# A change to a kernel

A Trainium2 kernel in Tile. Each change is traced through the code before it is run; then its result is given, and at the end why.

## The inputs

From the reference program:

~~~python
D_MODEL = 2048
BATCH = 1
SEQ = 512
DEPTH = 1
GRID_W = 64
R_HEADS = 16
R_HEAD_DIM = 64
R_WIDTH = R_HEADS * R_HEAD_DIM
DECAY_LORA = 64
ICLR_LORA = 64
A_Q_HEADS = 16
A_KV_HEADS = 4
A_HEAD_DIM = 64
A_GROUP = A_Q_HEADS // A_KV_HEADS
A_WIDTH = A_Q_HEADS * A_HEAD_DIM
A_KV_WIDTH = A_KV_HEADS * A_HEAD_DIM
AXIS_DIM = A_HEAD_DIM // 2
Q_BLOCK = 128
ROPE_THETA = 10000.0
N_BRANCHES = 2
NORM_EPS = 1e-6
GN_EPS = 64e-5
SHIFT_SIZES = (R_WIDTH, R_WIDTH, R_WIDTH, 2 * DECAY_LORA, 2 * ICLR_LORA)
SHIFT_WIDTH = 3 * R_WIDTH + 2 * DECAY_LORA + 2 * ICLR_LORA
REST_SIZES = (R_WIDTH, A_WIDTH, A_KV_WIDTH, A_KV_WIDTH, A_WIDTH, N_BRANCHES * D_MODEL)
D_IN = SHIFT_WIDTH + 2 * R_WIDTH // 2 * 1 + 2 * A_WIDTH + 2 * A_KV_WIDTH + N_BRANCHES * D_MODEL - R_WIDTH + R_WIDTH // 1 * 0
kernel_name = "hybrid_rwkv7_axial_gqa_gated_block"
_first_inputs = setup_inputs
_narrow_inputs = setup_inputs
~~~

The reference program's inputs, by name, type and shape:

~~~text
x: float32 [1, 512, 2048]
norm_g: float32 [1, 2048]
w_in: float32 [1, 2048, 11008]
shift_mu: float32 [1, 2, 3328]
w0: float32 [1, 2, 1024]
w_up: float32 [1, 2, 64, 1024]
a0: float32 [1, 2, 1024]
a_up: float32 [1, 2, 64, 1024]
k_k: float32 [1, 1024]
k_a: float32 [1, 1024]
r_k: float32 [1, 1024]
gn_w: float32 [1, 1024]
gn_b: float32 [1, 1024]
q_norm_g: float32 [1, 64]
k_norm_g: float32 [1, 64]
w_branch_rwkv: float32 [1, 1024, 2048]
w_branch_attn: float32 [1, 1024, 2048]
w_out: float32 [1, 2048, 2048]
final_norm_g: float32 [2048]
~~~

## The kernel

This version passes the check below.

~~~python
from contextlib import ExitStack, nullcontext
import numpy as np
import concourse.bass as bass
import concourse.tile as tile
from concourse import mybir
F32 = mybir.dt.float32
F32R = mybir.dt.float32r
AF = mybir.ActivationFunctionType
ALU = mybir.AluOpType
AX = mybir.AxisListType
PSUM = bass.MemoryType.PSUM
DRAM = bass.MemoryType.DRAM
T = 512
D = 2048
NKT = 16
C = 64
NC = T // C
NT = 8
NSTRIP = 86
HS = float(np.exp(-0.5))
NORM_EPS = 1e-6
GN_EPS = 64e-5
S_R, S_K, S_V, S_WD, S_AD, S_Z, S_Q, S_KA, S_VA, S_ZA, S_GR, S_GA = 0, 8, 16, 24, 25, 26, 34, 42, 44, 46, 54, 70
P_NG, P_MU0, P_MU1, P_W0, P_A0, P_KK, P_KA, P_RK, P_GW, P_GB, P_QG, P_KG = 0, 16, 42, 68, 84, 100, 108, 116, 124, 132, 140, 141
NPAR = 142
def constants():
    ident = np.eye(128, dtype=np.float32)
    s = np.arange(128)[:, None] % C
    t = np.arange(C)[None, :]
    mk = np.zeros((128, 2, 2, 2, C), np.float32)
    for d in range(2):
        strict = (t > s) if d == 0 else (t < s)
        incl = (t >= s) if d == 0 else (t <= s)
        mk[:, d, 0, 0], mk[:, d, 0, 1] = strict, incl
        mk[:, d, 1, 0], mk[:, d, 1, 1] = incl, strict
    reset = np.ones((128, T), np.float32)
    reset[:, ::C] = 0.0
    half = np.arange(128)[:, None] // C
    hs = (half == np.arange(2)[None, :]).astype(np.float32)
    blk = (half == np.arange(128)[None, :] // C).astype(np.float32)
    j = np.arange(32)[None, :]
    low = (np.arange(128)[:, None] % 32 > j).astype(np.float32)
    one = (np.arange(128)[:, None] % 32 == j).astype(np.float32)
    small = np.concatenate([ident, mk.reshape(128, 512), reset, hs, blk, low, one], axis=1)
    f32 = np.float32
    rows = T // 64
    row = np.repeat(np.arange(rows, dtype=f32), 64)
    col = np.tile(np.arange(64, dtype=f32), rows)
    freqs = (f32(10000.0) ** (-np.arange(0, 32, 2, dtype=f32) / f32(32))).astype(f32)
    ang = np.concatenate([row[:, None] * freqs, col[:, None] * freqs], axis=-1).astype(f32)
    cos, sin = np.cos(ang).astype(f32).T, np.sin(ang).astype(f32).T
    ch = (np.arange(128) % 64) // 2
    sign = np.where(np.arange(128) % 2 == 0, -1.0, 1.0).astype(f32)[:, None]
    rope = np.concatenate([cos[ch], sin[ch] * sign], axis=1)
    return np.ascontiguousarray(small), np.ascontiguousarray(rope)
K_ID, K_MK, K_RST, K_HS, K_BLK, K_LOW, K_ONE = 0, 128, 640, 1152, 1154, 1282, 1314
NCON = 1346
def layout(inputs):
    a = {n: np.asarray(v) for n, v in inputs.items()}
    cols = lambda v: v.reshape(-1, 128).T
    rep = lambda v: np.concatenate([v, v]).reshape(128, 1)
    mu = a["shift_mu"][0]
    par = np.concatenate([
        cols(a["norm_g"][0]), cols(mu[0]), cols(mu[1]),
        cols(a["w0"][0]), cols(a["a0"][0]),
        cols(a["k_k"][0]), cols(a["k_a"][0]), cols(a["r_k"][0]),
        cols(a["gn_w"][0]), cols(a["gn_b"][0]),
        rep(a["q_norm_g"][0]), rep(a["k_norm_g"][0])], axis=1)
    up = np.concatenate([a["w_up"][0], a["a_up"][0]])
    up = np.concatenate([up, up], axis=1)
    up = up.reshape(4, 128, NT, 128).transpose(2, 1, 0, 3)
    strips = lambda w, n: w.reshape(w.shape[0] // 128, 128, n, 128).transpose(2, 1, 0, 3)
    con, rope = constants()
    out = dict(
        x=a["x"][0], par=par, up=up,
        w_in=strips(a["w_in"][0], NSTRIP),
        wbr=strips(a["w_branch_rwkv"][0], 16),
        wba=strips(a["w_branch_attn"][0], 16),
        wo=a["w_out"][0].reshape(16, 128, 4, 512).transpose(2, 1, 0, 3),
        fg=np.broadcast_to(a["final_norm_g"][None], (128, D)),
        con=con, rope=rope)
    return {n: np.ascontiguousarray(v) for n, v in out.items()}
class Weave:
    UNIT = 650
    def __init__(self, dense):
        self.t = 0
        self.dense = dense
        self.tasks = []
        self.flags = {}
        self.seq = 0
    def flag(self, name, lag=0):
        self.flags[name] = self.t + lag
    def has(self, name):
        return name in self.flags and self.flags[name] <= self.t
    def add(self, prio, gen):
        self.tasks.append([prio, self.seq, self.t, None, gen])
        self.seq += 1
    def run(self, keep=False):
        while self.tasks or (not keep and not self.dense.empty()):
            ready = [k for k in self.tasks if k[2] <= self.t and (k[3] is None or self.has(k[3]))]
            if ready:
                k = min(ready)
                try:
                    cost, wait, need = next(k[4])
                    self.t += cost
                    k[2], k[3] = self.t + wait, need
                except StopIteration:
                    self.tasks.remove(k)
            elif self.dense.step(self):
                self.t += self.UNIT
            else:
                times = [k[2] for k in self.tasks if k[3] is None or k[3] in self.flags]
                times += [self.flags[k[3]] for k in self.tasks if k[3] in self.flags]
                times = [v for v in times if v > self.t]
                assert times, "stuck"
                self.t = min(times)
class Dense:
    AHEAD = 3
    def __init__(self, load, mult):
        self.load, self.mult = load, mult
        self.strips = []
        self.queue = []
        self.pending = None
    def add(self, spec, need=None):
        self.strips.append((need, spec))
    def empty(self):
        return not (self.strips or self.queue or self.pending)
    def _feed(self, weave):
        while len(self.queue) < self.AHEAD:
            if self.pending is None:
                for j, (need, spec) in enumerate(self.strips):
                    if need is None or weave.has(need):
                        del self.strips[j]
                        self.pending = [spec, 0]
                        if "pre" in spec:
                            spec["pre"]()
                        break
                else:
                    return
            spec, q = self.pending
            self.queue.append([spec, q, self.load(spec, q), 0])
            self.pending = [spec, q + 1] if q + 1 < spec["nq"] else None
    def step(self, weave):
        self._feed(weave)
        if not self.queue:
            return False
        part = self.queue[0]
        spec, q, w, j = part
        self.mult(spec, q, w, j)
        part[3] += 1
        if part[3] == 4:
            self.queue.pop(0)
            if q + 1 == spec["nq"]:
                spec["done"](spec["acc"])
                if "flag" in spec:
                    weave.flag(spec["flag"], 3000)
        return True
OPT = dict(manual=True, tls=True, sub="dve")
def context(nc):
    return tile.TileContext(nc, schedule_with_timeline_sim=OPT["tls"])
def emit(nc, tc, A, out, dbg=None):
    with (tc.manual_schedule(engines={mybir.EngineType.PE}) if OPT["manual"] else nullcontext()):
        emit_all(nc, tc, A, out, dbg)
def emit_all(nc, tc, A, out, dbg):
    ve, ac, po, pe, sp = nc.vector, nc.scalar, nc.gpsimd, nc.tensor, nc.sync
    def f(ap):
        return ap.bitcast(F32)
    def tap(name, ap):
        if dbg is not None and name in dbg:
            sp.dma_start(out=dbg[name], in_=ap)
    top = ExitStack()
    cp = top.enter_context(tc.tile_pool(name="cp", bufs=1))
    big = top.enter_context(tc.tile_pool(name="big", bufs=1))
    wp = top.enter_context(tc.tile_pool(name="wp", bufs=2))
    ps = top.enter_context(tc.tile_pool(name="ps", bufs=2, space=PSUM))
    dr = top.enter_context(tc.tile_pool(name="dr", bufs=1, space=DRAM))
    con = cp.tile([128, NCON], F32, name="con")
    par = cp.tile([128, NPAR], F32, name="par")
    ident = con[:, K_ID:K_ID + 128]
    mk = con[:, K_MK:K_MK + 512].rearrange("p (d e t) -> p d e t", d=2, e=2)
    rst = con[:, K_RST:K_RST + T]
    hs2 = con[:, K_HS:K_HS + 2]
    blk = cp.tile([128, 128], F32R, name="blk")
    der = cp.tile([128, 66], F32, name="der")
    mhalf = cp.tile([128, 16], F32, name="mhalf")
    c0 = der[:, 0:26]
    oka = der[:, 26:34]
    wah = der[:, 34:66]
    pc = lambda i: par[:, i:i + 1]
    ch = lambda ap: ap.rearrange("p (c t) -> p c t", t=C)
    lo_, hi_ = slice(0, 64), slice(64, 128)
    def rsqrt(dst, src, n):
        po.tensor_tensor(out=dst, in0=src, in1=mhalf[:, :n], op=ALU.pow)
    def split(dst_hi, dst_lo, src, eng=None):
        ac.copy(dst_hi, src)
        (eng or ve).tensor_tensor(out=dst_lo, in0=src, in1=f(dst_hi), op=ALU.subtract)
    fsp = dr.tile([NSTRIP - S_Z, 128, T], F32, name="fsp")
    osp = dr.tile([NT, 128, T], F32, name="osp")
    tsp = dr.tile([NT, 128, 4, T], F32, name="tsp")
    hh = big.tile([128, NKT, T], F32R, name="hh", tag="hi")
    hl = big.tile([128, NKT, T], F32R, name="hl", tag="lo")
    def load(spec, q):
        raw = wp.tile([128, 4, 128], F32, tag="raw", name="raw", bufs=4)
        sp.dma_start(out=raw, in_=spec["src"][:, q * 4:(q + 1) * 4, :])
        wh = wp.tile([128, 4, 128], F32R, tag="wh", name="wh", bufs=3)
        wl = wp.tile([128, 4, 128], F32R, tag="wl", name="wl", bufs=3)
        split(wh, wl, raw)
        return wh, wl
    def mult(spec, q, w, j):
        kt = q * 4 + j
        if kt == 0:
            spec["acc"] = ps.tile([128, T], F32, tag="acc", name="acc", bufs=2)
        acc, (xh, xl) = spec["acc"], spec["x"]
        last = kt == spec["nq"] * 4 - 1
        pe.matmul(acc, lhsT=w[0][:, j, :], rhs=xh[:, kt, :], start=(kt == 0), stop=False)
        pe.matmul(acc, lhsT=w[0][:, j, :], rhs=xl[:, kt, :], start=False, stop=False)
        pe.matmul(acc, lhsT=w[1][:, j, :], rhs=xh[:, kt, :], start=False, stop=last)
    dense = Dense(load, mult)
    W = Weave(dense)
    def strip(s, done, need=None, flag=None):
        spec = dict(src=A["w_in"][s], nq=4, x=(hh, hl), done=done)
        if flag:
            spec["flag"] = flag
        dense.add(spec, need)
    def shifted(acc, s, dst):
        ac.activation(dst, acc, AF.Copy, scale=c0[:, s:s + 1])
        ve.scalar_tensor_tensor(out=dst[:, 1:T], in0=acc[:, 0:T - 1], scalar=pc(P_MU0 + s), in1=dst[:, 1:T], op0=ALU.mult, op1=ALU.add)
        ve.scalar_tensor_tensor(out=dst[:, 0:T - 1], in0=acc[:, 1:T], scalar=pc(P_MU1 + s), in1=dst[:, 0:T - 1], op0=ALU.mult, op1=ALU.add)
    with tc.tile_pool(name="xp", bufs=1) as xp, tc.tile_pool(name="xps", bufs=3, space=PSUM) as xps:
        xt = []
        for tt in range(4):
            t_ = xp.tile([128, D], F32, name=f"x{tt}")
            sp.dma_start(out=t_, in_=A["x"][tt * 128:(tt + 1) * 128, :])
            xt.append(t_)
            if tt == 0:
                ac.dma_start(out=con, in_=A["con"])
                ac.dma_start(out=par, in_=A["par"])
        po.memset(mhalf, -0.5)
        ac.copy(blk, con[:, K_BLK:K_BLK + 128])
        ve.tensor_tensor(out=c0, in0=par[:, P_MU0:P_MU0 + 26], in1=par[:, P_MU1:P_MU1 + 26], op=ALU.add)
        ve.tensor_scalar(out=c0, in0=c0, scalar1=-1.0, scalar2=1.0, op0=ALU.mult, op1=ALU.add)
        ve.tensor_scalar(out=oka, in0=par[:, P_KA:P_KA + 8], scalar1=-1.0, scalar2=1.0, op0=ALU.mult, op1=ALU.add)
        ve.tensor_scalar(out=wah, in0=par[:, P_W0:P_W0 + 32], scalar1=0.5, scalar2=None, op0=ALU.mult)
        for tt in range(4):
            sq = xp.tile([128, D], F32, name="xsq", tag="xsq", bufs=1)
            ss = xp.tile([128, 2], F32, name=f"ss{tt}")
            ac.activation(sq, xt[tt], AF.Square, accum_out=ss[:, 0:1])
            ve.tensor_scalar(out=ss[:, 0:1], in0=ss[:, 0:1], scalar1=1.0 / D, scalar2=NORM_EPS, op0=ALU.mult, op1=ALU.add)
            rsqrt(ss[:, 1:2], ss[:, 0:1], 1)
            ve.tensor_scalar(out=xt[tt], in0=xt[tt], scalar1=ss[:, 1:2], scalar2=None, op0=ALU.mult)
        for kt in range(NKT):
            pt = xps.tile([128, T], F32, name="xT", tag="xT")
            for tt in range(4):
                pe.transpose(pt[:, tt * 128:(tt + 1) * 128], xt[tt][:, kt * 128:(kt + 1) * 128], ident)
            ac.activation(hh[:, kt, :], pt, AF.Copy, scale=pc(P_NG + kt))
            ve.scalar_tensor_tensor(out=hl[:, kt, :], in0=pt, scalar=pc(P_NG + kt), in1=f(hh[:, kt, :]), op0=ALU.mult, op1=ALU.subtract)
    ra = ExitStack()
    rw = ra.enter_context(tc.tile_pool(name="rw", bufs=1))
    pr_ = ra.enter_context(tc.tile_pool(name="psr", bufs=3, space=PSUM))
    def g_tile(nm):
        return pr_.tile([128, T], F32, tag="g", name=nm, bufs=3)
    def c_tile(nm):
        return pr_.tile([128, T], F32, tag="c", name=nm, bufs=3)
    AL = rw.tile([128, 2, NC, 2, 128], F32, name="AL")
    L2 = rw.tile([128, 2, NC, 2, 128], F32, name="L2")
    XP = rw.tile([128, 2, NC, 128], F32, name="XP")
    LQ = rw.tile([128, NC, 128], F32, name="LQ")
    po.memset(L2, 0.0)
    po.memset(XP, 0.0)
    po.memset(LQ, 0.0)
    L2b = L2.rearrange("p d c e (h t) -> p d c (e h) t", h=2)
    def temp(nm, dt=F32):
        return rw.tile([128, T], dt, name=nm, tag="e", bufs=4)
    st = rw.tile([128, 4, T], F32R, name="st", tag="bko")
    def lowrank_in(base, s):
        def done(acc):
            y = temp("lw")
            shifted(acc, s, y)
            if base == 0:
                ac.activation(y, y, AF.Tanh)
            for d in range(2):
                a0, b0 = (0, 64) if d == 0 else (64, 0)
                ac.copy(st[a0:a0 + 64, base + d], y[a0:a0 + 64])
                ve.tensor_tensor(out=st[b0:b0 + 64, base + d], in0=y[a0:a0 + 64], in1=f(st[a0:a0 + 64, base + d]), op=ALU.subtract)
        return done
    def lowrank():
        yield 0, 0, "ad"
        for i in range(NT):
            ur = rw.tile([128, 4, 128], F32, name="ur", tag="e", bufs=4)
            uh = rw.tile([128, 4, 128], F32R, name="uh", tag="e", bufs=4)
            ul = rw.tile([128, 4, 128], F32R, name="ul", tag="e", bufs=4)
            ac.dma_start(out=ur, in_=A["up"][i])
            split(uh, ul, ur)
            yield 0, 3000, None
            for j in range(4):
                pw = g_tile("pw")
                pe.matmul(pw, lhsT=uh[:, j, :], rhs=st[:, j], start=True, stop=False)
                pe.matmul(pw, lhsT=ul[:, j, :], rhs=st[:, j], start=False, stop=True)
                col = j * 8 + i
                la = temp("la0")
                ac.activation(la, pw, AF.Tanh, scale=0.5, bias=wah[:, col:col + 1])
                ac.dma_start(out=tsp[i, :, j], in_=la)
                yield 432, 600, None
            W.flag(f"low{i}", 3000)
        W.flag("low")
    rkv = {}
    def shift_strip(nm, i, s):
        def done(acc):
            dst = rw.tile([128, T], F32, name=nm, tag=nm)
            rkv[nm, i] = dst
            shifted(acc, s, dst)
        strip(s, done, need=None if i == 0 else f"B{i - 1}", flag=f"{nm}{i}")
    def filler(s):
        def done(acc):
            tg = wp.tile([128, T], F32, tag="tg", name="tg", bufs=2)
            if S_Q <= s < S_ZA:
                ac.copy(tg, acc)
            else:
                ac.activation(tg, acc, AF.Tanh, scale=0.5)
                if s < S_GR:
                    ve.scalar_tensor_tensor(out=tg, in0=tg, scalar=1.0, in1=acc, op0=ALU.add, op1=ALU.mult)
            ac.dma_start(out=fsp[s - S_Z], in_=tg)
        strip(s, done)
    fact = {}
    def stage_a(i):
        for nm in ("k", "r", "v"):
            yield 0, 0, f"{nm}{i}"
        yield 0, 0, f"low{i}"
        if i:
            yield 0, 0, f"B{i - 1}"
        k, r = rkv["k", i], rkv["r", i]
        la = rw.tile([128, 4, T], F32, name="la")
        sp.dma_start(out=la, in_=tsp[i])
        kk = rw.tile([128, T], F32, name="kk")
        sq = temp("sq")
        ac.activation(sq, k, AF.Square, scale=pc(P_KK + i))
        ac.activation(kk, k, AF.Copy, scale=pc(P_KK + i))
        yield 0, 1500, None
        pss = g_tile("pss")
        for tt in range(4):
            pe.matmul(pss[:, 2 * tt:2 * tt + 2], lhsT=sq[:, tt * 128:(tt + 1) * 128], rhs=hs2, start=True, stop=True)
        rs = rw.tile([128, 16], F32, name="rs")
        ve.tensor_scalar(out=rs[:, 0:8], in0=pss[:, 0:8], scalar1=1e-24, scalar2=None, op0=ALU.max)
        rsqrt(rs[:, 8:16], rs[:, 0:8], 8)
        rb = temp("rb").rearrange("p (t h c) -> p t h c", t=4, h=2)
        ve.tensor_copy(rb, rs[:, 8:16].rearrange("p (t h) -> p t h", h=2).unsqueeze(3).to_broadcast([128, 4, 2, C]))
        ve.tensor_scalar(out=la, in0=la, scalar1=0.5, scalar2=0.5, op0=ALU.mult, op1=ALU.add)
        yield 250, 4500, None
        prb = g_tile("prb")
        for tt in range(4):
            pe.transpose(prb[:, tt * 128:(tt + 1) * 128], rb[:, tt].rearrange("p h c -> p (h c)"), ident)
        ve.tensor_tensor(out=kk, in0=kk, in1=prb, op=ALU.mult)
        ks = rw.tile([128, T], F32, name="ks", bufs=2)
        dirs = []
        for d in range(2):
            sg, a = la[:, d], la[:, 2 + d]
            cs = rw.tile([128, T], F32, name=f"cs{d}")
            ve.tensor_tensor_scan(cs, rst, sg, 0.0, ALU.mult, ALU.add)
            if d == 0:
                po.tensor_tensor(out=sg, in0=cs, in1=sg, op=ALU.subtract)
                ci, ce = cs, sg
            else:
                ve.tensor_tensor(out=ch(cs), in0=ch(cs)[:, :, C - 1:C].to_broadcast([128, NC, C]), in1=ch(cs), op=ALU.subtract)
                po.tensor_tensor(out=sg, in0=cs, in1=sg, op=ALU.add)
                ci, ce = sg, cs
            ke = rw.tile([128, T], F32, name=f"ke{d}")
            ve.tensor_scalar(out=ke, in0=a, scalar1=pc(P_KA + i), scalar2=oka[:, i:i + 1], op0=ALU.mult, op1=ALU.add)
            po.tensor_tensor(out=ke, in0=ke, in1=k, op=ALU.mult)
            po.tensor_tensor(out=a, in0=a, in1=kk, op=ALU.mult)
            dirs.append((ci, ce, a, ke))
        po.tensor_tensor(out=ks, in0=dirs[0][3], in1=dirs[1][3], op=ALU.add)
        ve.scalar_tensor_tensor(out=ks, in0=r, scalar=pc(P_RK + i), in1=ks, op0=ALU.mult, op1=ALU.mult)
        fact[i] = (kk, ks, dirs)
        W.flag(f"A{i}", 6000)
        yield 428, 0, None
    def tile_task(i):
        yield 0, 0, f"A{i}"
        yield 0, 0, f"D{i - 1}" if i else "low"
        r, v = rkv["r", i], rkv["v", i]
        kk, ks, dirs = fact[i]
        BK = rw.tile([128, 2, NC, 128], F32, name="BK", tag="bko")
        PC = rw.tile([128, 2, NC], F32, name="PC")
        for d in range(2):
            ci, ce, b, ke = dirs[d]
            e = temp("e1")
            ac.activation(e, ce, AF.Exp, scale=-HS)
            for h0, eo, sl in ((0, 0, 0), (64, 1, 1)):
                ve.scalar_tensor_tensor(out=AL[h0:h0 + 64, d, :, eo, sl * C:(sl + 1) * C], in0=ch(kk)[h0:h0 + 64], scalar=-1.0,
                                        in1=ch(e)[h0:h0 + 64], op0=ALU.mult, op1=ALU.mult)
            e = temp("e2")
            ac.activation(e, ci, AF.Exp, scale=-HS)
            for h0, eo, sl in ((0, 0, 1), (64, 1, 0)):
                po.tensor_tensor(out=AL[h0:h0 + 64, d, :, eo, sl * C:(sl + 1) * C], in0=ch(r)[h0:h0 + 64], in1=ch(e)[h0:h0 + 64], op=ALU.mult)
            po.tensor_scalar(out=PC[:, d, :].unsqueeze(2), in0=ch(e)[:, :, C - 1:C] if d == 0 else ch(e)[:, :, 0:1],
                             scalar1=1.0, scalar2=0.0, op0=ALU.mult, op1=ALU.add)
            e = temp("e3")
            ac.activation(e, ci, AF.Exp, scale=HS)
            for src, s0 in ((b, 0), (ke, 1)):
                for h0 in (0, 64):
                    sl = s0 if h0 == 0 else 1 - s0
                    ve.tensor_tensor(out=BK[h0:h0 + 64, d, :, sl * C:(sl + 1) * C], in0=ch(src)[h0:h0 + 64], in1=ch(e)[h0:h0 + 64], op=ALU.mult)
        ch_, cl_ = temp("ch_", F32R), temp("cl_", F32R)
        split(ch_, cl_, ks, po)
        pv = g_tile("pv")
        for j in range(4):
            pe.transpose(pv[:, j * 128:(j + 1) * 128], v[:, j * 128:(j + 1) * 128], ident)
        VT = rw.tile([128, 4, 128], F32, name="VT")
        ac.copy(VT, pv.rearrange("p (j c) -> p j c", j=4))
        yield 428, 7500, None
        LB = rw.tile([128, 2, NC, C], F32, name="LB", tag="lb")
        for c in range(0, NC, 2):
            two = slice(c, c + 2)
            lr = []
            for eo in range(2):
                h0 = 64 * eo
                p_ = g_tile("lr").rearrange("p (d c t) -> p d c t", d=2, c=2)
                for d in range(2):
                    for j in range(2):
                        pe.matmul(p_[:, d, j, :], lhsT=BK[h0:h0 + 64, d, c + j, :], rhs=AL[h0:h0 + 64, d, c + j, eo, :], start=True, stop=True)
                lr.append(p_)
            m2 = lambda rows, eo, c0_, c1_: mk[rows, :, eo, c0_:c1_].unsqueeze(2).to_broadcast([64, 2, 2, c1_ - c0_])
            ac.copy(LB[lo_, :, two, :], lr[0][lo_, :, :, 0:C])
            ve.tensor_tensor(out=AL[hi_, :, two, 0, :], in0=lr[0][hi_], in1=m2(hi_, 0, 0, 128), op=ALU.mult)
            ve.tensor_tensor(out=L2[lo_, :, two, 0, C:128], in0=lr[0][lo_, :, :, C:128], in1=m2(lo_, 0, C, 128), op=ALU.mult)
            ac.copy(LB[hi_, :, two, :], lr[1][hi_, :, :, C:128])
            ve.tensor_tensor(out=AL[lo_, :, two, 1, :], in0=lr[1][lo_], in1=m2(lo_, 1, 0, 128), op=ALU.mult)
            ve.tensor_tensor(out=L2[hi_, :, two, 1, 0:C], in0=lr[1][hi_, :, :, 0:C], in1=m2(hi_, 1, 0, C), op=ALU.mult)
            yield 1720, 1000, None
        FT = rw.tile([128, 2, NC, 32], F32, name="FT")
        din = dr.tile([64, 32, 32], F32, name="din", bufs=2)
        dout = dr.tile([64, 32, 32], F32, name="dout", bufs=2)
        for q in range(4):
            b0 = (q % 2) * 32
            rows = slice(q * 32, q * 32 + 32)
            ve.transpose(FT[rows, 0], LB[rows, 0, :, b0:b0 + 32])
            ve.tensor_copy(FT[rows, 1], LB[rows, 1, :, b0:b0 + 32])
            sp.dma_start(out=din[q * 16:q * 16 + 16].rearrange("c s t -> s c t"), in_=FT[rows].rearrange("s d c t -> s (d c) t"))
        B = rw.tile([64, 32, 32], F32, name="B")
        sp.dma_start(out=B, in_=din)
        for q in range(4):
            rows = slice(q * 32, q * 32 + 32)
            ob, e0 = 32 - (q % 2) * 32, (q // 2) * 64
            ve.tensor_copy(LQ[rows, :, e0 + ob:e0 + ob + 32], LB[rows, q % 2, :, ob:ob + 32])
        tm = rw.tile([64, 256], F32, name="tm")
        se = ve if OPT["sub"] == "dve" else po
        for s in range(1, 31):
            n = 31 - s
            tv = tm[:, :n * s].rearrange("p (a b) -> p a b", b=s)
            se.tensor_tensor(out=tv, in0=B[:, s + 1:32, s:s + 1].to_broadcast([64, n, s]), in1=B[:, s:s + 1, 0:s].to_broadcast([64, n, s]), op=ALU.mult)
            se.tensor_tensor(out=B[:, s + 1:32, 0:s], in0=B[:, s + 1:32, 0:s], in1=tv, op=ALU.add)
        sp.dma_start(out=dout, in_=B)
        RR = rw.tile([128, 2, 2, NC, 32], F32, name="RR", tag="lb")
        Rs, RT = RR[:, 0], RR[:, 1]
        for q in range(4):
            rows = slice(q * 32, q * 32 + 32)
            sp.dma_start(out=Rs[rows].rearrange("s d c t -> s (d c) t"), in_=dout[q * 16:q * 16 + 16].rearrange("c s t -> s c t"))
        wide = lambda ap: ap.unsqueeze(1).to_broadcast([128, 2 * NC, 32])
        Rf = Rs.rearrange("p d c t -> p (d c) t")
        ve.tensor_tensor(out=Rf, in0=Rf, in1=wide(con[:, K_LOW:K_LOW + 32]), op=ALU.mult)
        ve.tensor_tensor(out=Rf, in0=Rf, in1=wide(con[:, K_ONE:K_ONE + 32]), op=ALU.add)
        ve.transpose(RT.rearrange("p d c t -> p (d c t)"), Rs.rearrange("p d c t -> p (d c t)"))
        XA = rw.tile([128, NC, 32], F32, name="XA")
        XB = rw.tile([128, NC, 32], F32, name="XB")
        X, XT = (Rs, RT), (RT, Rs)
        for q in range(4):
            rows = slice(q * 32, q * 32 + 32)
            ve.tensor_copy(XA[rows], X[q % 2][rows, q % 2])
        for q in range(4):
            rows = slice(q * 32, q * 32 + 32)
            ve.tensor_copy(XB[rows], XT[1 - q % 2][rows, 1 - q % 2])
            for d in range(2):
                ac.copy(XP[rows, d, :, q * 32:(q + 1) * 32], XT[d][rows, d])
        for d in range(2):
            for g in range(2):
                tb = g_tile("tb").rearrange("p (c h t) -> p c h t", c=4, h=2)
                for j in range(4):
                    pe.transpose(tb[:, j].rearrange("p h t -> p (h t)"), BK[:, d, 4 * g + j, :], ident)
                ac.copy(L2b[:, d, 4 * g:4 * g + 4, 0:4:3, :], tb)
                yield 428, 700, None
        pcf = g_tile("pcf")
        pe.matmul(pcf, lhsT=blk, rhs=ch_, start=True, stop=False)
        pe.matmul(pcf, lhsT=blk, rhs=cl_, start=False, stop=True)
        ve.tensor_tensor(out=ks, in0=pcf, in1=v, op=ALU.mult)
        W.flag(f"B{i}")
        yield 432, OPT.get("subwait", 34000), None
        pq = g_tile("pq").rearrange("p (c t) -> p c t", t=32)
        for c in range(NC):
            pe.matmul(pq[:, c, :], lhsT=LQ[:, c, :], rhs=XA[:, c, :], start=True, stop=True)
        for q in range(4):
            rows = slice(q * 32, q * 32 + 32)
            o0 = (q // 2) * 64 + 32 - (q % 2) * 32
            ac.copy(LQ[rows, :, o0:o0 + 32], pq[rows, 0:NC, :])
        yield 450, 1700, None
        px = g_tile("px").rearrange("p (c t) -> p c t", t=32)
        for c in range(NC):
            pe.matmul(px[:, c, :], lhsT=LQ[:, c, :], rhs=XB[:, c, :], start=True, stop=True)
        for q in range(4):
            rows = slice(q * 32, q * 32 + 32)
            o0 = (q // 2) * 64 + 32 - (q % 2) * 32
            ac.copy(XP[rows, q % 2, :, o0:o0 + 32], px[rows, 0:NC, :])
        yield 450, 0, None
        O = rw.tile([128, 2, 2 * NC, C], F32, name="O", tag="bko")
        SV = None
        for n in range(NC):
            cc = (n, NC - 1 - n)
            both = slice(n, 2 * NC - n, 2 * NC - 1 - 2 * n)
            if SV is None:
                SV = rw.tile([128, 2, 2, 2, C], F32, name="SV", bufs=2)
                po.memset(SV[0:64, :, 0, 0, :], 0.0)
                po.memset(SV[64:128, :, 1, 0, :], 0.0)
            for d in range(2):
                rv = (cc[d] % 2) * 64
                for eo, v0 in ((0, 64), (1, 0)):
                    src = VT[rv:rv + 64, cc[d] // 2, eo * C:(eo + 1) * C]
                    po.tensor_scalar(out=SV[v0:v0 + 64, d, eo], in0=src.unsqueeze(1).to_broadcast([64, 2, C]),
                                     scalar1=1.0, scalar2=0.0, op0=ALU.mult, op1=ALU.add)
            pa = c_tile("pa").rearrange("p (d e x) -> p d e x", d=2, e=4)
            for d in range(2):
                for eo in range(2):
                    pe.matmul(pa[:, d, eo, :], lhsT=AL[:, d, cc[d], eo, :], rhs=SV[:, d, eo, 0, :], start=True, stop=True)
            a0s = rw.tile([128, 2, C], F32, name="a0s", bufs=2)
            ac.copy(a0s[0:64], pa[0:64, :, 0, :])
            ac.copy(a0s[64:128], pa[64:128, :, 1, :])
            ac.copy(O[64:128, 0, both, :], pa[64:128, :, 0, :])
            ac.copy(O[0:64, 0, both, :], pa[0:64, :, 1, :])
            sd = rw.tile([128, 2, 2, C], F32, name="sd", bufs=2)
            if n < NC - 1:
                for d in range(2):
                    for eo in range(2):
                        h = slice(64 * eo, 64 * eo + 64)
                        po.tensor_scalar(out=sd[h, d, eo, :], in0=SV[h, d, eo, 0, :], scalar1=PC[h, d, cc[d]:cc[d] + 1], scalar2=0.0, op0=ALU.mult, op1=ALU.add)
            yield 450, 500, None
            pu = c_tile("pu").rearrange("p (d x) -> p d x", d=8)
            for d in range(2):
                pe.matmul(pu[:, d, :], lhsT=XP[:, d, cc[d], :], rhs=a0s[:, d, :], start=True, stop=True)
            ac.copy(SV[0:64, :, 0, 1, :], pu[0:64, 0:2, :])
            ac.copy(SV[64:128, :, 1, 1, :], pu[64:128, 0:2, :])
            yield 225, 500, None
            px2 = c_tile("px2").rearrange("p (d e x) -> p d e x", d=2, e=4)
            for d in range(2):
                for eo in range(2):
                    pe.matmul(px2[:, d, eo, :], lhsT=L2[:, d, cc[d], eo, :], rhs=SV[:, d, eo, 1, :], start=True, stop=True)
            if n < NC - 1:
                SN = rw.tile([128, 2, 2, 2, C], F32, name="SV", bufs=2)
                for d in range(2):
                    for eo in range(2):
                        h = slice(64 * eo, 64 * eo + 64)
                        ve.scalar_tensor_tensor(out=SN[h, d, eo, 0, :], in0=px2[h, d, eo, :], scalar=PC[h, d, cc[d]:cc[d] + 1], in1=sd[h, d, eo, :], op0=ALU.mult, op1=ALU.add)
                SV = SN
            ac.copy(O[64:128, 1, both, :], px2[64:128, :, 0, :])
            ac.copy(O[0:64, 1, both, :], px2[0:64, :, 1, :])
            if n < NC - 1:
                yield 450, 950, None
        ve.tensor_tensor(out=O[:, 0], in0=O[:, 0], in1=O[:, 1], op=ALU.add)
        ow = ch(temp("ow"))
        ve.tensor_tensor(out=ow, in0=O[:, 0, 0:NC, :], in1=O[:, 0, NC:2 * NC, :], op=ALU.add)
        W.flag(f"D{i}")
        W.add(2, stage_e(i, ow, ks))
        yield 450, 0, None
    def stage_e(i, ow, ks):
        s8 = rw.tile([128, 32], F32, name="s8")
        ve.tensor_reduce(out=s8[:, 0:8], in_=ow, axis=AX.X, op=ALU.add)
        ve.tensor_scalar(out=s8[:, 8:16], in0=s8[:, 0:8], scalar1=-1.0 / C, scalar2=None, op0=ALU.mult)
        ve.tensor_tensor(out=ow, in0=ow, in1=s8[:, 8:16].unsqueeze(2).to_broadcast([128, NC, C]), op=ALU.add)
        os_ = ch(temp("os_"))
        ac.activation(os_, ow, AF.Square)
        ve.tensor_reduce(out=s8[:, 16:24], in_=os_, axis=AX.X, op=ALU.add)
        ve.tensor_scalar(out=s8[:, 16:24], in0=s8[:, 16:24], scalar1=1.0 / C, scalar2=GN_EPS, op0=ALU.mult, op1=ALU.add)
        rsqrt(s8[:, 24:32], s8[:, 16:24], 8)
        ve.tensor_tensor(out=ow, in0=ow, in1=s8[:, 24:32].unsqueeze(2).to_broadcast([128, NC, C]), op=ALU.mult)
        gc = temp("gc")
        yield 0, 8500, None
        for g in range(2):
            pg = g_tile("pg").rearrange("p (c e t) -> p c e t", c=4, e=2)
            for j in range(4):
                pe.transpose(pg[0:64, j].rearrange("p e t -> p (e t)"), ow[:, 4 * g + j, :], ident)
            for eo, h0 in ((1, 0), (0, 64)):
                ac.copy(ch(gc)[h0:h0 + 64, 4 * g:4 * g + 4, :], pg[0:64, :, eo, :])
            yield 428, 0, None
        sz = rw.tile([128, T], F32, name="sz", tag="sz")
        sp.dma_start(out=sz, in_=fsp[i])
        ve.scalar_tensor_tensor(out=gc, in0=gc, scalar=pc(P_GW + i), in1=ks, op0=ALU.mult, op1=ALU.add)
        ve.scalar_tensor_tensor(out=gc, in0=gc, scalar=pc(P_GB + i), in1=sz, op0=ALU.add, op1=ALU.mult)
        po.dma_start(out=osp[i], in_=gc)
        tap(f"og{i}", gc)
    strip(S_WD, lowrank_in(0, S_WD), flag="wd")
    strip(S_AD, lowrank_in(2, S_AD), flag="ad")
    for i in range(NT):
        for nm, s in (("k", S_K), ("r", S_R), ("v", S_V)):
            shift_strip(nm, i, s + i)
    for s in [S_Z + j for j in range(8)] + [S_KA, S_KA + 1, S_VA, S_VA + 1] + [S_Q + j for j in range(8)] + [S_ZA + j for j in range(8)] + [S_GR + j for j in range(32)]:
        filler(s)
    W.add(4, lowrank())
    for i in range(NT):
        W.add(3, stage_a(i))
        W.add(0, tile_task(i))
    W.run(keep=True)
    ra.close()
    oap = top.enter_context(tc.tile_pool(name="oap", bufs=1))
    oah = oap.tile([128, NT, T], F32R, name="oah")
    oal = oap.tile([128, NT, T], F32R, name="oal")
    aa = ExitStack()
    at = aa.enter_context(tc.tile_pool(name="at", bufs=1))
    pa_ = aa.enter_context(tc.tile_pool(name="psa", bufs=2, space=PSUM))
    rope = at.tile([128, 2, T], F32, name="rope")
    sp.dma_start(out=rope, in_=A["rope"].rearrange("p (u t) -> p u t", u=2))
    KH = at.tile([128, 4, T], F32R, name="KH")
    KL = at.tile([128, 4, T], F32R, name="KL")
    VS = at.tile([128, 4, 4, 2, C], F32R, name="VS")
    swap = [j ^ 1 for j in range(32)]
    def p_tile(nm, tag):
        return pa_.tile([128, T], F32, tag=tag, name=nm, bufs=2)
    def reload(s):
        t_ = at.tile([128, T], F32, name="re", tag="re", bufs=4)
        sp.dma_start(out=t_, in_=fsp[s - S_Z])
        return t_
    def head_square(x):
        sq = at.tile([128, T], F32, name="hsq", tag="hsq", bufs=2)
        ac.activation(sq, x, AF.Square)
        return sq
    def head_rsqrt(sq, nm):
        pss = p_tile("hss", "pt")
        for tt in range(4):
            pe.matmul(pss[:, 2 * tt:2 * tt + 2], lhsT=sq[:, tt * 128:(tt + 1) * 128], rhs=hs2, start=True, stop=True)
        rs = at.tile([128, 16], F32, name=nm, bufs=2)
        ve.tensor_scalar(out=rs[:, 0:8], in0=pss[:, 0:8], scalar1=1.0 / C, scalar2=NORM_EPS, op0=ALU.mult, op1=ALU.add)
        rsqrt(rs[:, 8:16], rs[:, 0:8], 8)
        return rs[:, 8:16]
    def rotate(x):
        sw = at.tile([128, T], F32, name="sw", tag="sw", bufs=2)
        ve.stream_shuffle(sw, x, swap)
        po.tensor_tensor(out=sw, in0=sw, in1=rope[:, 1], op=ALU.mult)
        ve.tensor_tensor(out=x, in0=x, in1=rope[:, 0], op=ALU.mult)
        ve.tensor_tensor(out=x, in0=x, in1=sw, op=ALU.add)
    def k_task(j):
        acc = reload(S_KA + j)
        sq = head_square(acc)
        kx = at.tile([128, T], F32, name="kx", tag="qx", bufs=2)
        ac.activation(kx, acc, AF.Copy, scale=pc(P_KG))
        yield 0, 3500, None
        rs = head_rsqrt(sq, "krs")
        rb = at.tile([128, 4, 2, C], F32, name="krb", tag="hsq", bufs=2)
        ve.tensor_copy(rb, rs.rearrange("p (t h) -> p t h", h=2).unsqueeze(3).to_broadcast([128, 4, 2, C]))
        yield 250, 4000, None
        prb = p_tile("kprb", "pt")
        for tt in range(4):
            pe.transpose(prb[:, tt * 128:(tt + 1) * 128], rb[:, tt].rearrange("p h c -> p (h c)"), ident)
        ve.tensor_tensor(out=kx, in0=kx, in1=prb, op=ALU.mult)
        rotate(kx)
        for e in range(2):
            h, n, m = 2 * j + e, slice(64 * e, 64 * e + 64), slice(64 - 64 * e, 128 - 64 * e)
            ac.copy(KH[n, h], kx[n])
            ac.copy(KH[m, h], kx[n])
            ve.tensor_tensor(out=KL[n, h], in0=kx[n], in1=f(KH[n, h]), op=ALU.subtract)
            ve.tensor_tensor(out=KL[m, h], in0=kx[n], in1=f(KH[n, h]), op=ALU.subtract)
        W.flag(f"K{j}", 6000)
        yield 428, 0, None
    def v_task(j):
        vx = reload(S_VA + j)
        yield 0, 3500, None
        pv = p_tile("avT", "pt")
        for kt in range(4):
            pe.transpose(pv[:, kt * 128:(kt + 1) * 128], vx[:, kt * 128:(kt + 1) * 128], ident)
        pv = pv.rearrange("p (k h c) -> p h k c", k=4, h=2)
        for e in range(2):
            ac.copy(VS[:, 2 * j + e, :, 0, :], pv[:, e])
            ve.tensor_tensor(out=VS[:, 2 * j + e, :, 1, :], in0=pv[:, e], in1=f(VS[:, 2 * j + e, :, 0, :]), op=ALU.subtract)
        yield 428, 0, None
    Qs, heads = {}, {}
    def q_task(i):
        yield 0, 0, f"U{8 * (i - 1) - 1}" if i >= 2 else "KV"
        acc = reload(S_Q + i)
        sq = head_square(acc)
        qx = at.tile([128, T], F32, name="qx", tag="qx", bufs=2)
        ac.activation(qx, acc, AF.Copy, scale=pc(P_QG))
        rotate(qx)
        QQ = []
        for e in range(2):
            n, m = slice(64 * e, 64 * e + 64), slice(64 - 64 * e, 128 - 64 * e)
            Q = at.tile([128, T], F32R, name="Q", bufs=4)
            ac.copy(Q[n], qx[n])
            ve.tensor_tensor(out=Q[m], in0=qx[n], in1=f(Q[n]), op=ALU.subtract)
            QQ.append(Q)
        yield 0, 3500, None
        rs = head_rsqrt(sq, "qrs")
        qs = at.tile([128, 16], F32, name="qs", bufs=2)
        ve.tensor_scalar(out=qs[:, 0:8], in0=rs, scalar1=C ** -0.5, scalar2=None, op0=ALU.mult)
        ve.tensor_scalar(out=qs[:, 8:16], in0=rs, scalar1=-(C ** -0.5), scalar2=None, op0=ALU.mult)
        Qs[i] = (QQ, qs, at.tile([128, T], F32, name="oa", bufs=2))
        W.flag(f"Q{i}", 5000)
        yield 250, 0, None
    def unit(u):
        i, e, tt = u // 8, u // 4 % 2, u % 4
        kv = (2 * i + e) // 4
        yield 0, 0, f"Q{i}"
        yield 0, 0, f"K{kv // 2}"
        if u >= 3:
            yield 0, 0, f"U{u - 3}"
        QQ, qs, oa = Qs[i]
        Q = QQ[e]
        n = slice(64 * e, 64 * e + 64)
        tok = slice(tt * 128, (tt + 1) * 128)
        sc = p_tile("sc", "sc")
        pe.matmul(sc, lhsT=Q[:, tok], rhs=KH[:, kv], start=True, stop=False)
        pe.matmul(sc, lhsT=Q[:, tok], rhs=KL[:, kv], start=False, stop=True)
        st_ = at.tile([128, 4], F32, name="st_", bufs=4)
        ve.tensor_reduce(out=st_[:, 0:1], in_=sc, axis=AX.X, op=ALU.max)
        ve.tensor_tensor(out=st_[:, 1:2], in0=st_[:, 0:1], in1=qs[:, 8 + 2 * tt + e:9 + 2 * tt + e], op=ALU.mult)
        pr = at.tile([128, T], F32, name="pr", bufs=3)
        ac.activation(pr, sc, AF.Exp, scale=qs[:, 2 * tt + e:2 * tt + e + 1], bias=st_[:, 1:2], accum_out=st_[:, 2:3])
        ve.reciprocal(st_[:, 3:4], st_[:, 2:3])
        ve.tensor_scalar(out=pr, in0=pr, scalar1=st_[:, 3:4], scalar2=None, op0=ALU.mult)
        yield 432, 2600, None
        pt = p_tile("pT", "pt")
        for kt in range(4):
            pe.transpose(pt[:, kt * 128:(kt + 1) * 128], pr[:, kt * 128:(kt + 1) * 128], ident)
        ph = at.tile([128, T], F32R, name="ph", bufs=2)
        pl = at.tile([128, T], F32R, name="pl", bufs=2)
        split(ph, pl, pt)
        yield 428, 1300, None
        if tt == 0:
            heads[i, e] = p_tile("po", "po")
        pout = heads[i, e]
        for w_, p_ in ((0, ph), (1, pl)):
            for kt in range(4):
                pe.matmul(pout[:, tok], lhsT=VS[:, kv, kt].rearrange("p u c -> p (u c)"), rhs=p_[:, kt * 128:(kt + 1) * 128],
                          start=(w_ == 0 and kt == 0), stop=(w_ == 1 and kt == 3))
        if tt == 3:
            ov = at.tile([64, T], F32, name="ov", bufs=1)
            ac.copy(ov, pout[64:128])
            ve.tensor_tensor(out=oa[n], in0=pout[0:64], in1=ov, op=ALU.add)
            if e == 1:
                sz = reload(S_ZA + i)
                po.tensor_tensor(out=oa, in0=oa, in1=sz, op=ALU.mult)
                split(oah[:, i], oal[:, i], oa)
                tap(f"oa{i}", oa)
                if i == NT - 1:
                    W.flag("oa", 6000)
        W.flag(f"U{u}")
        yield 432, 0, None
    def kv_task():
        for j in range(2):
            yield from k_task(j)
            yield from v_task(j)
        W.flag("KV")
    W.add(0, kv_task())
    for i in range(NT):
        W.add(3, q_task(i))
    for u in range(64):
        W.add(10 + u, unit(u))
    W.run(keep=True)
    aa.close()
    br = aa.enter_context(tc.tile_pool(name="br", bufs=1))
    oq = br.tile([128, 2 * NT, T], F32R, name="oq")
    sa = br.tile([128, NKT, T], F32, name="sa")
    for i in range(NT):
        og = br.tile([128, T], F32, name="og", bufs=2)
        po.dma_start(out=og, in_=osp[i])
        split(oq[:, i], oq[:, NT + i], og, po)
    mm, gates = [], {}
    def share(d, src, x, s, last):
        def pre():
            t_ = br.tile([128, T], F32, name="tgm", bufs=3)
            po.dma_start(out=t_, in_=fsp[s - S_Z + d])
            gates[s, d] = t_
        def done(acc):
            tg = gates[s, d]
            if last and not mm:
                mm.append(big.tile([128, NKT, T], F32R, name="mh", tag="hi"))
                mm.append(big.tile([128, NKT, T], F32R, name="ml", tag="lo"))
            if not last:
                ve.scalar_tensor_tensor(out=sa[:, d], in0=tg, scalar=1.0, in1=acc, op0=ALU.add, op1=ALU.mult)
            else:
                ve.scalar_tensor_tensor(out=tg, in0=tg, scalar=1.0, in1=acc, op0=ALU.add, op1=ALU.mult)
                po.tensor_tensor(out=tg, in0=tg, in1=sa[:, d], op=ALU.add)
                split(mm[0][:, d], mm[1][:, d], tg)
                tap(f"m{d}", tg)
        dense.add(dict(src=src[d], nq=2, x=x, done=done, pre=pre))
    for d in range(NKT):
        share(d, A["wba"], (oah, oal), S_GA, False)
    for d in range(NKT):
        share(d, A["wbr"], (oq[:, 0:NT], oq[:, NT:2 * NT]), S_GR, True)
    W.run()
    aa.close()
    mh, ml = mm
    with tc.tile_pool(name="fo", bufs=1) as fo, tc.tile_pool(name="psf", bufs=6, space=PSUM) as pf:
        fg = fo.tile([128, D], F32, name="fg")
        sp.dma_start(out=fg, in_=A["fg"])
        res = [fo.tile([128, D], F32, name=f"res{tt}") for tt in range(4)]
        sqs = fo.tile([128, 4, 8], F32, name="sqs")
        for tt in range(4):
            sp.dma_start(out=res[tt], in_=A["x"][tt * 128:(tt + 1) * 128, :])
        for e in range(4):
            new = lambda: pf.tile([128, T], F32, tag="of", name="of", bufs=6)
            old = lambda: ps.tile([128, T], F32, tag="acc", name="acc", bufs=2)
            accs = [new(), new(), new(), new()] if e % 2 == 0 else [new(), new(), old(), old()]
            for dt in range(NKT):
                raw = wp.tile([128, 4, 128], F32, name="raw", tag="raw", bufs=4)
                rawf = raw.rearrange("p a b -> p (a b)")
                sp.dma_start(out=rawf, in_=A["wo"][e, :, dt, :])
                wh = wp.tile([128, 4, 128], F32R, tag="wh", name="wh", bufs=3)
                wl = wp.tile([128, 4, 128], F32R, tag="wl", name="wl", bufs=3)
                split(wh, wl, raw)
                whf, wlf = wh.rearrange("p a b -> p (a b)"), wl.rearrange("p a b -> p (a b)")
                for tt in range(4):
                    tok = slice(tt * 128, (tt + 1) * 128)
                    pe.matmul(accs[tt], lhsT=mh[:, dt, tok], rhs=whf, start=(dt == 0), stop=False)
                    pe.matmul(accs[tt], lhsT=mh[:, dt, tok], rhs=wlf, start=False, stop=False)
                    pe.matmul(accs[tt], lhsT=ml[:, dt, tok], rhs=whf, start=False, stop=(dt == NKT - 1))
            for tt in range(4):
                part = res[tt][:, e * 512:(e + 1) * 512]
                ve.scalar_tensor_tensor(out=part, in0=accs[tt], scalar=0.25, in1=part, op0=ALU.mult, op1=ALU.add)
                jk = fo.tile([128, T], F32, name="junk", bufs=2)
                ac.activation(jk, part, AF.Square, accum_out=sqs[:, tt, e:e + 1])
        for tt in range(4):
            s_ = sqs[:, tt]
            ve.tensor_reduce(out=s_[:, 4:5], in_=s_[:, 0:4], axis=AX.X, op=ALU.add)
            ve.tensor_scalar(out=s_[:, 5:6], in0=s_[:, 4:5], scalar1=1.0 / D, scalar2=NORM_EPS, op0=ALU.mult, op1=ALU.add)
            rsqrt(s_[:, 6:7], s_[:, 5:6], 1)
            ve.scalar_tensor_tensor(out=res[tt], in0=res[tt], scalar=s_[:, 6:7], in1=fg, op0=ALU.mult, op1=ALU.mult)
            sp.dma_start(out=out[tt * 128:(tt + 1) * 128, :], in_=res[tt])
    top.close()
def kernel(**inputs):
    import concourse.bacc as bacc
    from concourse.bass_utils import run_bass_kernel_spmd
    arrays = layout(inputs)
    nc = bacc.Bacc("TRN2", target_bir_lowering=False, num_devices=1)
    feed, A = {}, {}
    for n, v in arrays.items():
        feed[f"in_{n}_dram"] = v
        A[n] = nc.dram_tensor(f"in_{n}_dram", v.shape, mybir.dt.from_np(v.dtype), kind="ExternalInput").ap()
    out = nc.dram_tensor("out_0_dram", (T, D), F32, kind="ExternalOutput").ap()
    with context(nc) as tc:
        emit(nc, tc, A, out)
    r = run_bass_kernel_spmd(nc, [feed], core_ids=[0])
    return r.results[0]["out_0_dram"].reshape(1, T, D)
~~~

## The check

Each version is built for the chip and then run in the instruction-level simulator with its race detector on. The run must end, and the outputs must be finite and agree with the reference within bounds. A version can fail by a data race, a semaphore race, a deadlock, NaN or inf, wrong values, a read of memory that it has not written, or a refusal by the build. The simulator fills memory that was never written with NaN and refuses most reads of bytes that still belong to an earlier tile. Tile gives a tile its slot at its first write; tiles of one tag take their slots in the order in which the code first writes them, while other ready work may be reordered; a deadlock over slots is found when the kernel is built. The race detector takes semaphore waits and drains, with what follows from them, as order. Queue order serves between TensorE's matmuls and transposes, except in the row-tile case below; on another engine it does not order a compute instruction's write after an earlier compute instruction's read, whatever the distance. It also counts as data races, when nothing orders them, two engines on one PSUM bank and 32-partition quadrant, reads included; two matmuls from different row tiles of one tiling mode into one bank and quadrant; and two Pool instructions in which different Q7 cores both read or both write the same 16 partitions, the cores being counted from each operand's start partition. A wait on an engine's compute instruction covers its earlier compute instructions. Most reads of SBUF or PSUM bytes last written under another tensor's name are refused, padding included.

## Change 1, to the kernel above

~~~diff
--- before.py
+++ after.py
@@ -328,7 +328,7 @@
         yield 0, 0, f"low{i}"
         if i:
             yield 0, 0, f"B{i - 1}"
-        k, r = rkv["k", i], rkv["r", i]
+        k, r, v = rkv["k", i], rkv["r", i], rkv["v", i]
         la = rw.tile([128, 4, T], F32, name="la")
         sp.dma_start(out=la, in_=tsp[i])
         kk = rw.tile([128, T], F32, name="kk")
@@ -352,9 +352,11 @@
         ve.tensor_tensor(out=kk, in0=kk, in1=prb, op=ALU.mult)
         ks = rw.tile([128, T], F32, name="ks", bufs=2)
         dirs = []
+        BK = rw.tile([128, 2, NC, 128], F32, name="BK", tag="bko")
+        PC = rw.tile([128, 2, NC], F32, name="PC", bufs=2)
         for d in range(2):
             sg, a = la[:, d], la[:, 2 + d]
-            cs = rw.tile([128, T], F32, name=f"cs{d}")
+            cs = temp("cs0") if d == 0 else rw.tile([128, T], F32, name="cs1")
             ve.tensor_tensor_scan(cs, rst, sg, 0.0, ALU.mult, ALU.add)
             if d == 0:
                 po.tensor_tensor(out=sg, in0=cs, in1=sg, op=ALU.subtract)
@@ -363,50 +365,41 @@
                 ve.tensor_tensor(out=ch(cs), in0=ch(cs)[:, :, C - 1:C].to_broadcast([128, NC, C]), in1=ch(cs), op=ALU.subtract)
                 po.tensor_tensor(out=sg, in0=cs, in1=sg, op=ALU.add)
                 ci, ce = sg, cs
-            ke = rw.tile([128, T], F32, name=f"ke{d}")
+            ke = ks if d == 0 else temp("ke1")
             ve.tensor_scalar(out=ke, in0=a, scalar1=pc(P_KA + i), scalar2=oka[:, i:i + 1], op0=ALU.mult, op1=ALU.add)
             po.tensor_tensor(out=ke, in0=ke, in1=k, op=ALU.mult)
             po.tensor_tensor(out=a, in0=a, in1=kk, op=ALU.mult)
-            dirs.append((ci, ce, a, ke))
-        po.tensor_tensor(out=ks, in0=dirs[0][3], in1=dirs[1][3], op=ALU.add)
+            e2 = rw.tile([128, T], F32, name=f"e2{d}")
+            ac.activation(e2, ci, AF.Exp, scale=-HS)
+            ac.activation(ci, ci, AF.Exp, scale=HS)
+            ac.activation(ce, ce, AF.Exp, scale=-HS)
+            po.tensor_scalar(out=PC[:, d, :].unsqueeze(2), in0=ch(e2)[:, :, C - 1:C] if d == 0 else ch(e2)[:, :, 0:1],
+                             scalar1=1.0, scalar2=0.0, op0=ALU.mult, op1=ALU.add)
+            for src, s0 in ((a, 0), (ke, 1)):
+                for h0 in (0, 64):
+                    sl = s0 if h0 == 0 else 1 - s0
+                    ve.tensor_tensor(out=BK[h0:h0 + 64, d, :, sl * C:(sl + 1) * C], in0=ch(src)[h0:h0 + 64], in1=ch(ci)[h0:h0 + 64], op=ALU.mult)
+            dirs.append((ce, e2))
+        po.tensor_tensor(out=ks, in0=ks, in1=ke, op=ALU.add)
         ve.scalar_tensor_tensor(out=ks, in0=r, scalar=pc(P_RK + i), in1=ks, op0=ALU.mult, op1=ALU.mult)
-        fact[i] = (kk, ks, dirs)
+        ch_, cl_ = temp("ch_", F32R), temp("cl_", F32R)
+        split(ch_, cl_, ks, po)
+        fact[i] = (kk, ks, dirs, BK, PC, ch_, cl_)
         W.flag(f"A{i}", 6000)
         yield 428, 0, None
     def tile_task(i):
         yield 0, 0, f"A{i}"
         yield 0, 0, f"D{i - 1}" if i else "low"
         r, v = rkv["r", i], rkv["v", i]
-        kk, ks, dirs = fact[i]
-        BK = rw.tile([128, 2, NC, 128], F32, name="BK", tag="bko")
-        PC = rw.tile([128, 2, NC], F32, name="PC")
+        kk, ks, dirs, BK, PC, ch_, cl_ = fact[i]
         for d in range(2):
-            ci, ce, b, ke = dirs[d]
-            e = temp("e1")
-            ac.activation(e, ce, AF.Exp, scale=-HS)
+            e1, e2 = dirs[d]
             for h0, eo, sl in ((0, 0, 0), (64, 1, 1)):
                 ve.scalar_tensor_tensor(out=AL[h0:h0 + 64, d, :, eo, sl * C:(sl + 1) * C], in0=ch(kk)[h0:h0 + 64], scalar=-1.0,
-                                        in1=ch(e)[h0:h0 + 64], op0=ALU.mult, op1=ALU.mult)
-            e = temp("e2")
-            ac.activation(e, ci, AF.Exp, scale=-HS)
+                                        in1=ch(e1)[h0:h0 + 64], op0=ALU.mult, op1=ALU.mult)
             for h0, eo, sl in ((0, 0, 1), (64, 1, 0)):
-                po.tensor_tensor(out=AL[h0:h0 + 64, d, :, eo, sl * C:(sl + 1) * C], in0=ch(r)[h0:h0 + 64], in1=ch(e)[h0:h0 + 64], op=ALU.mult)
-            po.tensor_scalar(out=PC[:, d, :].unsqueeze(2), in0=ch(e)[:, :, C - 1:C] if d == 0 else ch(e)[:, :, 0:1],
-                             scalar1=1.0, scalar2=0.0, op0=ALU.mult, op1=ALU.add)
-            e = temp("e3")
-            ac.activation(e, ci, AF.Exp, scale=HS)
-            for src, s0 in ((b, 0), (ke, 1)):
-                for h0 in (0, 64):
-                    sl = s0 if h0 == 0 else 1 - s0
-                    ve.tensor_tensor(out=BK[h0:h0 + 64, d, :, sl * C:(sl + 1) * C], in0=ch(src)[h0:h0 + 64], in1=ch(e)[h0:h0 + 64], op=ALU.mult)
-        ch_, cl_ = temp("ch_", F32R), temp("cl_", F32R)
-        split(ch_, cl_, ks, po)
-        pv = g_tile("pv")
-        for j in range(4):
-            pe.transpose(pv[:, j * 128:(j + 1) * 128], v[:, j * 128:(j + 1) * 128], ident)
-        VT = rw.tile([128, 4, 128], F32, name="VT")
-        ac.copy(VT, pv.rearrange("p (j c) -> p j c", j=4))
-        yield 428, 7500, None
+                (po if d else ve).tensor_tensor(out=AL[h0:h0 + 64, d, :, eo, sl * C:(sl + 1) * C], in0=ch(r)[h0:h0 + 64], in1=ch(e2)[h0:h0 + 64], op=ALU.mult)
+        yield 0, OPT.get('fwait',6000), None
         LB = rw.tile([128, 2, NC, C], F32, name="LB", tag="lb")
         for c in range(0, NC, 2):
             two = slice(c, c + 2)
@@ -426,7 +419,12 @@
             ve.tensor_tensor(out=AL[lo_, :, two, 1, :], in0=lr[1][lo_], in1=m2(lo_, 1, 0, 128), op=ALU.mult)
             ve.tensor_tensor(out=L2[hi_, :, two, 1, 0:C], in0=lr[1][hi_, :, :, 0:C], in1=m2(hi_, 1, 0, C), op=ALU.mult)
             yield 1720, 1000, None
-        FT = rw.tile([128, 2, NC, 32], F32, name="FT")
+        pv = g_tile("pv")
+        for j in range(4):
+            pe.transpose(pv[:, j * 128:(j + 1) * 128], v[:, j * 128:(j + 1) * 128], ident)
+        VT = rw.tile([128, 4, 128], F32, name="VT", bufs=1)
+        ac.copy(VT, pv.rearrange("p (j c) -> p j c", j=4))
+        FT = rw.tile([128, 2, NC, 32], F32, name="FT", tag="ft")
         din = dr.tile([64, 32, 32], F32, name="din", bufs=2)
         dout = dr.tile([64, 32, 32], F32, name="dout", bufs=2)
         for q in range(4):
@@ -459,8 +457,8 @@
         ve.tensor_tensor(out=Rf, in0=Rf, in1=wide(con[:, K_LOW:K_LOW + 32]), op=ALU.mult)
         ve.tensor_tensor(out=Rf, in0=Rf, in1=wide(con[:, K_ONE:K_ONE + 32]), op=ALU.add)
         ve.transpose(RT.rearrange("p d c t -> p (d c t)"), Rs.rearrange("p d c t -> p (d c t)"))
-        XA = rw.tile([128, NC, 32], F32, name="XA")
-        XB = rw.tile([128, NC, 32], F32, name="XB")
+        XX = rw.tile([128, 2, NC, 32], F32, name="XX", tag="ft")
+        XA, XB = XX[:, 0], XX[:, 1]
         X, XT = (Rs, RT), (RT, Rs)
         for q in range(4):
             rows = slice(q * 32, q * 32 + 32)
@@ -499,7 +497,7 @@
             o0 = (q // 2) * 64 + 32 - (q % 2) * 32
             ac.copy(XP[rows, q % 2, :, o0:o0 + 32], px[rows, 0:NC, :])
         yield 450, 0, None
-        O = rw.tile([128, 2, 2 * NC, C], F32, name="O", tag="bko")
+        O = rw.tile([128, 2, 2 * NC, C], F32, name="O", tag="lb")
         SV = None
         for n in range(NC):
             cc = (n, NC - 1 - n)
~~~

### Trace

1. The hunks, in order.
 - `stage_a` also fetches `v`.
 - `BK` (tag `bko`) and `PC` (now `bufs=2`) are made in `stage_a`. `cs0` moves to tag `e`, and `cs1` keeps its own.
 - `ke` becomes `ks` for d=0 and a tag `e` temp for d=1. New tiles `e20` and `e21` appear, and the exponentials run in place on `ci` and `ce`. The `PC` and `BK` writes move in, and so do `ch_`, `cl_` (tag `e`) and their split.
 - `tile_task` loses those lines and keeps the `AL` products. The d=0 r-product goes to VectorE.
 - `pv`/`VT` move after the `lr` loop. `FT` takes tag `ft`.
 - `XA`, `XB` become halves of `XX`, tag `ft`.
 - `O` moves from `bko` to `lb`.

2. Operands and space. The moved `po` operations read SBUF only, and the in-place `ac.activation(ci, ci, ...)` is SBUF to SBUF. Per partition, `cs0`, `ke0`, `ke1`, `XA` and `XB` leave their own slots (2+2+2+1+1 KiB). `e20` and `e21` enter (4 KiB), with a second `PC` of 64 bytes. `FT` and `XX` are 2 KiB each in one slot. The pool shrinks, so space closes.

3. In-place values. For d=0, `ci = cs` and `ce = sg`. `e2` reads `ci` before `ac.activation(ci, ci, AF.Exp, scale=HS)` overwrites it, and `PC` reads `e2`. `BK` reads exp(HS·ci), as the removed `e3` did, and `dirs` carries `(ce, e2)`, the former `e1` and `e2`. `ks` holds ke0 and `po.tensor_tensor(out=ks, in0=ks, in1=ke, ...)` adds ke1, because `ke` is then the d=1 tile. The arithmetic is the same.

4. Do the tags `ft` and `lb` cycle? `FT` is last read by the `din` DMAs, and `XX` is first written after `B` and `dout` return, so `FT` is free by then. `LB` is last read by the `LQ` copies, `RR` by the `XP` copies and `XB`, and `O` is first written later in the chain. `LB` of the next tile waits for D{i-1}, which is after the `O` reads are emitted. Both tags go forward.

5. Tag `bko` has one slot. Its tenants are `st`, then each `BK`. For i≥1, `stage_a(i)` waits for `B{i-1}`, which is flagged after the `tb` transposes and the `lr` matmuls have read the old `BK`, so those reads precede. For i=0 the prior tenant is `st`, read by every `pe.matmul(pw, ..., rhs=st[:, j], ...)` in `lowrank`, up to its i=7. In the passing code `BK` was made after `yield 0, 0, f"D{i - 1}" if i else "low"`, which puts tile 0 after all of `lowrank`. `stage_a(0)` waits only for `k0`, `r0`, `v0` and `low0`. Is `lowrank` finished by then?

6. Run the Weave. A dense step adds 650 and a strip has 16 steps. Strip `ad` ends with step 32, which begins at 20150, so its flag holds from 23150, and `lowrank` starts at 23400. One trip takes 5 dense steps (covering 3000) plus 4 × (432 + 650), that is 7578 units and 9 dense steps. `low0` is flagged at 30978 + 3000. Strip `v0` ends with step 80, 44 steps after step 36. That falls in trip 4, begun at 23400 + 4·7578 = 53712, and the step begins at 56962 + 2·1082 + 432 = 59558. The flag holds from 62558.

7. `stage_a(0)` starts at 62590, inside trip 5. It resumes at 64540 for `pss`, costs 250, and waits 4500 to 69290. Meanwhile trip 5 runs j=0 to 3 and ends at 69118, where trip 6 emits `ur`, `uh`, `ul`. At 69768 `stage_a(0)` emits its last part: `prb`, `cs0`, `ke1`, the `BK` writes, `ch_`, `cl_`. The 32 matmuls of trips 0 to 7 stand at 24 emitted by then, and trips 6 and 7 come later in the code.

8. Follow the slots. The first `BK` write needs the `bko` slot, held by `st` until the trip 7 matmuls. Those are emitted after this part.

9. Can trips 6 and 7 proceed while `BK` waits? `la = temp("la0")` of trip 6 is a tag `e` tile whose first write comes in the code after those of `cs0`, `ke1`, `ch_` and `cl_`, and Tile keeps that order within a tag. `ch_` is split from `ks`. The add into `ks` must follow the `BK` reads of `ks` as ke0 (write after read), and also those of the d=1 half follow the same `BK` slot. So `ch_` waits for `BK`, `BK` for `st`, `st` for trip 7, and trip 7 for tag `e` tiles ordered after `ch_`.

10. Does the cycle vanish without the order rule? `uh` and `ul` of trip 6 are live until their j=3 matmul, and `cs0` is live until `BK` reads it as `ci`. `ke1` is likewise held at least until `BK` reads it as `ke`. That is four slots of `bufs=4`, so `la0` has none. The `pw` tiles have three `g` slots, released by the Tanh into `la0`, so the j=3 matmul cannot free `uh` and `ul`. The cycle stands on slot counts as well.

11. Would `ch_` and `cl_` alone also block? They are read by `pcf`, in `tile_task(0)` after flag `low`, so they would be held through trip 7, where `ur`, `uh`, `ul` need three slots at once and only two remain. A third route gives the same end. PE is under `manual_schedule`, so `pcf` cannot move ahead of the `pw` matmuls.

12. Remaining places. `PC` with `bufs=2` covers the overlap of tile i's chain with `stage_a(i+1)`. `kk` has one slot and its next write waits for B{i}, after the `AL` products of tile i. `VT` is rewritten only after D{i-1}. None fails before the slots do.

13. Weighing. The arithmetic and the tag moves of `O`, `FT` and `XX` hold. The early `BK`, together with the tag `e` tiles ahead of `lowrank`'s last trips, closes a cycle of slots that does not depend on run-time timing, since emission order is fixed in Python. The forecast is a deadlock over slots, found when the kernel is built.

Verdict before the run: it deadlocks (chance of passing: 4 in 100).

### Result

The version deadlocked.

~~~text
DeadlockException: Deadlock detected!
Tile la_1838 (needed by I-1839, InstDMACopy from kernel.py::333) is waiting for a slot of tag 'la' (without tag= or offset=, a tile's tag is its name) of pool 'rw' (bufs=1); all of that tag's slots are held by la_833.
Tile pw_1016 (needed by I-1017, InstMatmult from kernel.py::297) is waiting for a slot of tag 'g' of pool 'psr' (bufs=3); all of that tag's slots are held by pw_1000, pw_978, pw_987.
Tile BK_923 (needed by I-936, InstTensorTensor from kernel.py::381) is waiting for a slot of tag 'bko' of pool 'rw' (bufs=1); all of that tag's slots are held by st_254.
Tile wh_1039 (needed by I-1041, InstTensorCopy from kernel.py::195) is waiting for a slot of tag 'wh' (without tag= or offset=, a tile's tag is its name) of pool 'wp' (bufs=3); all of that tag's slots are held by wh_1008, wh_891, wh_968.
Tile raw_1146 (needed by I-1147, InstDMACopy from kernel.py::204) is waiting for a slot of tag 'raw' (without tag= or offset=, a tile's tag is its name) of pool 'wp' (bufs=4); all of that tag's slots are held by raw_1037, raw_1067, raw_1105, raw_1127.
If the tiles on a line above must be live at the same time, raise bufs= for their tag or give some of them another tag.
  line 831, in kernel: with context(nc) as tc:
~~~

## Trying a fix

Steps 5 to 10 found this: `BK_923` waits in `bko` behind `st_254`, while `pw_1016` waits behind three `pw` tiles in `g`. `stage_a(0)` must wait for `low`, as tile 0's `BK` formerly did. Separate 8 KiB slots would overrun the roughly 208 KiB available.

~~~diff
--- before.py
+++ after.py
@@ -326,5 +326,5 @@
         for nm in ("k", "r", "v"):
             yield 0, 0, f"{nm}{i}"
-        yield 0, 0, f"low{i}"
+        yield 0, 0, f"low{i}" if i else "low"
         if i:
             yield 0, 0, f"B{i - 1}"
~~~

Every reader of `st` and every `lowrank` temp is now emitted before tile 0's `BK`, `cs0`, `ke1`, `ch_` and `cl_`. Later tiles already follow `B{i-1}`. `O` raises tag `lb` from 4 to 8 KiB, which step 2 left out; the recount is near 207 KiB, so it should fit. In the tail `ch_`, `cl_`, `ow` and `os_` fill tag `e`, but `os_` frees its slot for `gc`. A hidden race among the moved operations is the main risk. Chance of passing: 84 in 100.

The patched version passed the check.

The run confirms that waiting for `low` breaks the slot cycle and that the slots fit; the patched version was not run on a chip. It cures the fault. It gives up tile 0's overlap with `lowrank`, more than needed: "`stage_a(0)` must wait for `low`" is too strong, since a wait for `low` just before `BK` would leave `sq`, `pss` and `prb` early. That place is not proven.

## Why change 1 failed

Steps 5, 8 and 9 had it right. The deciding rule is that a one-slot tag passes on only after its tenant's last use, and tiles of one tag are first written in code order. The order of first writes comes from the check's description; the message shows `BK` waiting for the slot that `st` holds. Before the change `BK` was made in `tile_task(0)` after `"low"`, so every read of `st` had already been emitted.

On a chip. The build stops while the instructions are being ordered, so no program exists and nothing reaches a chip.

The trace in hindsight. Steps 5, 6, 8 and 9 decided it. The message confirms `BK` behind `st`, and all three `g` slots held by `pw`, which step 10 names and not steps 5 to 9.

Step 2, "The pool shrinks", is false: `O` in `lb` raises that slot from 4 to 8 KiB, so the net is 8 KiB out, 8 KiB plus 64 bytes in.

Step 7, "The 32 matmuls of trips 0 to 7 stand at 24", is false: there are 32 `pw` tiles of two matmuls each, 48 of 64 emitted.

Step 10's slot-only cycle and step 11's separate `ch_`/`cl_` block were not run alone; the message prints no `e` line, so step 9's link through tag `e` is also read from the code. The patched version meets neither, because all of `stage_a(0)` now follows `"low"`.

To carry over. When a tile's first write moves to an earlier task, look for readers of the tenant whose slot it will take that are emitted only after that point. They are harmless if they can run without the moved tile. Check that nothing they need waits for it, through data, through the order of an engine, or through tiles that stand ahead in another shared tag.
